# A change to a kernel

A Trainium2 kernel in raw Bass. Each change is traced through the code before it is run; then its result is given, and at the end why.

## The inputs

From the reference program:

~~~python
D_MODEL = 1024
BATCH = 1
SEQ = 256
DEPTH = 2
GRID_W = 64
N_HEADS = 16
HEAD_DIM = D_MODEL // N_HEADS
MAX_WIN_ROWS = 8
WIN_COLS = 16
COL_QBLOCK = 16
COL_BAND = COL_QBLOCK + WIN_COLS
NEG_INF = -1e30
CONV_WIDTH = 3
PEER_HEADS = 8
PEER_N_KEYS = 128
PEER_N_EXPERTS = PEER_N_KEYS * PEER_N_KEYS
PEER_TOPK = 16
PEER_KEY_DIM = 256
PEER_HALF_DIM = PEER_KEY_DIM // 2
PEER_TOK_CHUNK = 128
N_MIXERS = 2
RMS_EPS = 1e-6
HEAD_DIM_2 = 64
ROPE_THETA = 10000.0
NORM_EPS = 1e-6
Q_BLOCK = 128
NEG_INF_2 = -1e30
FORCE_SELECT = 1e9
NSA_HEADS = 8
NSA_KV_GROUPS = 2
NSA_HEADS_PER_GROUP = NSA_HEADS // NSA_KV_GROUPS
NSA_CMP_LEN = 32
NSA_CMP_STRIDE = 16
NSA_SEL_LEN = 64
NSA_SEL_TOPK = 16
NSA_WINDOW = 512
NSA_BRANCHES = 3
MOBA_HEADS = 8
MOBA_BLOCK = 256
MOBA_TOPK = 3
MEM_LEN = 256
MEM_HEADS = 4
RET_HEADS = 4
RET_QK_DIM = D_MODEL // RET_HEADS
RET_V_DIM = 2 * D_MODEL // RET_HEADS
RET_CHUNK = 128
NSA_Q_W = NSA_HEADS * HEAD_DIM_2
NSA_KV_W = NSA_KV_GROUPS * HEAD_DIM_2
def setup_inputs(seed=0):
    out = dict(first_inputs(seed))
    for name, value in second_inputs(seed + 1).items():
        if name != "x":
            out[name + "_2"] = value
    return out
def setup_inputs(seed=0):
    import zlib
    import numpy as np
    out = dict(_drawn_inputs(seed))
    spreads = {}
    factors = {'norm_ffn': 4.047,
     'l0_norm_g_2': 8.0,
     'l0_nsa_gate_b_2': 8.0,
     'l0_cmp_pe_k_2': 8.0,
     'l0_cmp_pe_v_2': 3.538,
     'l1_norm_g_2': 2.773,
     'l1_w_mem_kv_2': 3.07,
     'mem_norm_g_2': 8.0,
     'final_norm_g_2': 2.791}
    for name, (base, spread) in spreads.items():
        noise = np.random.default_rng([zlib.crc32(name.encode()), seed]).standard_normal(out[name].shape)
        drawn = base * np.exp(spread * noise) if base else spread * noise
        out[name] = jnp.asarray(drawn.astype(out[name].dtype))
    for name, factor in factors.items():
        out[name] = (out[name] * factor).astype(out[name].dtype)
    return out
~~~

## The kernel

This version passes the check below. Parts that the changes do not touch are left out, as marked.

~~~python
import math
from contextlib import ExitStack
import numpy as np
import concourse.bass as bass
from concourse import mybir
F32 = mybir.dt.float32
F32R = mybir.dt.float32r
BF16 = mybir.dt.bfloat16
U32 = mybir.dt.uint32
I32 = mybir.dt.int32
ALU = mybir.AluOpType
ACT = mybir.ActivationFunctionType
AX = mybir.AxisListType.X
P = 128
SEQ, D = 256, 1024
TT = SEQ // P
KT = D // P
CHUNK = 512
# ... lines 19 to 22 left out
NA_HEADS, HEAD = 16, 64
PEER_HEADS, N_KEYS, TOPK = 8, 128, 16
HP = 2 * PEER_HEADS
HK = PEER_HEADS * TOPK
# ... lines 27 to 41 left out
EVEN_W = _at
EVEN_OUT = 1280
ODD = {"rq": 0, "rk": 1024, "rv": 2048, "rz": 4096, "eq": 6144, "ez": 6400}
ODD_W = 6656
# ... lines 46 to 54 stand in the diff
P_QT, P_SC, P_KEYS, P_TOP = P_LOW, P_LOW + 4096, P_LOW + 8192, P_LOW + 10240
C_C, C_U, C_Y, C_YT = 2048, 4096, 8192, 10240
E_PROJ, E_T, E_ROPED = 0, 8752, 13872
E_NSA = 19968
# ... lines 59 to 65 left out
UNIT = 1024
UKT = 2
RAW, SPLIT = 4, 2
# ... lines 69 to 89 left out
        self.bank, self.turn, self.own = [], [], []
        self.filled, self.told = [0] * 8, [0] * 8
        self.next = {ring: 0 for ring in self.RINGS}
    def add(self, name, count=1, own=True, ring="all"):
        for _ in range(count):
            b = self.RINGS[ring][self.next[ring] % len(self.RINGS[ring])]
            self.next[ring] += 1
            self.at.setdefault(name, []).append(len(self.bank))
            self.bank.append(b)
            self.turn.append(self.filled[b])
            self.filled[b] += 1
            self.told[b] += own
            self.own.append(self.told[b] if own else None)
    def of(self, name, k=0):
        return self.at[name][k]
# ... lines 105 to 168 left out
def build(nc, d, out):
    ctx = ExitStack()
    with ctx:
        def sb(name, shape, dt=F32):
            return ctx.enter_context(nc.sbuf_tensor(name, shape, dt))
        sems = {}
        def sem(name):
            if name not in sems:
                sems[name] = ctx.enter_context(nc.semaphore(name))
            return sems[name]
# ... lines 179 to 187 left out
        resid = place("resid", [P, TT, D])
        xh, xl = place("xh", [P, KT, SEQ], F32R), place("xl", [P, KT, SEQ], F32R)
        raw = place("raw", [P, RAW, UNIT])
        wh, wl = place("wh", [P, SPLIT, UNIT], F32R), place("wl", [P, SPLIT, UNIT], F32R)
        arena = place("arena", [P, ARENA])
        aux = place("aux", [P, 7456])
        ident = place("ident", [P, P])
# ... lines 195 to 217 left out
        x_in = [xh, xl]
# ... lines 219 to 233 left out
        gh, gl = (place(n, [P, SPLIT, SEQ], F32R, at + k * 4 * SPLIT * SEQ) for k, n in enumerate(("gh", "gl")))
        assert at + 8 * SPLIT * SEQ <= place_of["ident"]
        banks = [ctx.enter_context(nc.psum_tensor(f"bank{b}", [P, 512], F32)) for b in range(8)]
# ... lines 237 to 244 left out
        def aux_view(off, *shape):
            n = math.prod(shape)
            names = "abcd"[:len(shape)]
            v = aux[:, off:off + n]
            if len(shape) == 1:
                return v
            return v.rearrange(f"p ({' '.join(names)}) -> p {' '.join(names)}",
                               **{c: s for c, s in zip(names[1:], shape[1:])})
        J = Jobs()
        units = []
        first_unit, chunk_end = {}, {}
# ... lines 256 to 289 left out
        for n in range(QKV_UNITS + 8):
            if n < QKV_UNITS and n % 4 == 0:
                J.add("qkv", 2, own=False, ring="projection")
            elif n == QKV_UNITS:
# ... lines 294 to 299 stand in the diff
                J.add(f"query{layer}", 2, own=False, ring="projection")
                if k == 0:
                    J.add(f"norm_peer{layer}", 2, ring=ring)
                elif k == ROWS_AFTER // 4:
# ... lines 304 to 310 stand in the diff
        J.add("norm_mem", 4, ring="projection"); J.add("mem0", 2, own=False, ring="projection")
        J.add("norm_even", 4, ring="other"); J.add("mem1", 2, own=False, ring="projection")
        OM = attention_order(MEM_HEADS)
# ... lines 314 to 340 left out
        def bank(j):
            return banks[J.bank[j]]
        filled = [sem(f"bank{b}_filled") for b in range(8)]
        read = [sem(f"bank{b}_read") for b in range(8)]
        def wait_filled(eng, j):
            if j in unit_of:
                eng.wait_ge(units_used, unit_of[j])
            else:
                eng.wait_ge(filled[J.bank[j]], J.own[j])
        def wait_read(eng, j):
            eng.wait_ge(read[J.bank[j]], J.turn[j] + 1)
        counts = {}
        def count(name):
            counts[name] = counts.get(name, 0) + 1
            return counts[name]
# ... lines 356 to 362 stand in the diff
        x_whole, x_high, x_low = sem("x_whole"), sem("x_high"), sem("x_low")
        extra_loaded = {n: sem(f"{n}_loaded") for n in ("bias0", "bias1", "bias2", "bias3", "keys", "cmpw", "decay", "gain", "mem", "masks", "lanes")}
        residual_ready = sem("residual_ready")
        RES = {n: i + 1 for i, n in enumerate(("wo", "peer0", "conv", "peer1", "between", "even", "odd"))}
        dve_step, act_step = sem("dve_step"), sem("act_step")
        squared, scale_ready = sem("norm_squared"), sem("norm_scale_ready")
        exponent = sem("exponent_set")
        summed, row_scale = sem("norm_summed"), sem("norm_row_scale")
        ret_shifted = sem("ret_variance_shifted")
        ret_var, ret_scale = sem("ret_variance"), sem("ret_scale")
        scores_shifted, weights_ready = sem("scores_shifted"), sem("weights_ready")
        top_ready, top_exp = sem("top_ready"), sem("top_exp")
        top_split = sem("choices_split")
        onehots, first_weighted = sem("onehots_ready"), sem("first_keys_weighted")
        rests_weighted = sem("first_keys_weighted_by_rests")
        products, weighted = sem("router_products"), sem("experts_weighted")
        held, late_weighted = sem("router_weights_held"), sem("late_experts_weighted")
        gelu_done = sem("gelu_done")
        g_high, g_low = sem("gated_high"), sem("gated_low")
        y_ready = sem("gated_y_ready")
        roped = sem("roped")
        cmp_ready, cmp_exp_in, cmp_exp = sem("cmp_ready"), sem("cmp_exp_in"), sem("cmp_exp")
        tables = sem("rope_tables")
        stored_out = sem("output_stored")
        nsa_gate = sem("nsa_gate")
        silu_done = sem("silu_done")
        ret_ready = sem("ret_scores_ready")
        conv_ready = sem("conv_ready")
        final_ready = sem("final_ready")
        gate_in = sem("gate_in")
        angle_ready = sem("angle_ready")
# ... lines 394 to 417 left out
        cmp_mask = aux_view(4096, 2, TT, 16)
        inv_freq = aux_view(4160, ROPES)
        cmp_small = aux_view(4320, 448)
        cosT, sinT, turns = aux_view(4768, TT, ROPES), aux_view(5088, TT, ROPES), aux_view(5408, TT, ROPES)
        trig = aux_view(4768, 2 * TT * ROPES)
        squares = aux_view(0, 4, 512)
# ... lines 424 to 429 stand in the diff
        EQ, EMQ, EMK, EEQ, EKS, EKW = 0, 4, 8, 12, 16, 18
        ev_proj = view(E_PROJ, TT, EVEN_W)
        od_proj = view(O_PROJ, TT, ODD_W)
# ... lines 433 to 456 left out
        na_q, na_k = view(L_QT, KT, SEQ), view(L_KT, KT, SEQ)
        na_v, na_o = view(L_V, TT, D), view(L_O, TT, D)
# ... lines 459 to 505 left out
        def top_out(t, i):
            return view(P_TOP, TT, 3, HK)[:, t, i, :]
        block = ctx.enter_context(nc.Block())
# ... lines 509 to 515 stand in the diff
                    sp.wait_ge(lo_ready, n - RAW + 1)
                dst = raw[:, n % RAW, 0:kts * cols].rearrange("p (k n) -> p k n", k=kts)
                sp.dma_start(dst, src).then_inc(landed[n % RAW], 16)
            n = 0
            while n < len(units):
# ... lines 521 to 525 left out
                for name in ("w_upT", "w_down"):
                    with sp.Fori(0, N_KEYS // RAW) as i:
                        for k in range(RAW):
                            sp.wait_ge(lo_ready, unit_wait(n + k - RAW + 1, i))
# ... lines 530 to 533 left out
            sp.wait_ge(final_ready, 1)
            for t in range(TT):
                sp.dma_start(out[t * P:(t + 1) * P, :], resid[:, t, :]).then_inc(stored_out, 16)
            sp.wait_ge(stored_out, 16 * TT)
        @block.gpsimd
        def _(pool):
            def const(dst, src):
                pool.dma_start(dst, src).then_inc(const_loaded, 16)
            pool.dma_start(ident[:], d["c_ident"]).then_inc(norm_loaded, 16)
            pool.dma_start(gains[:], d["gains"]).then_inc(norm_loaded, 16)
# ... lines 544 to 546 left out
            def row_scales(name):
# ... lines 548 to 551 left out
                if name in SCALES or name == "final":
                    pool.tensor_tensor(small[:, 6:8], small[:, 4:6], small[:, 58:60], ALU.pow).then_inc(row_scale, 1)
                    return
                summed_up(pool.tensor_tensor(small[:, 4:6], small[:, 4:6], small[:, 58:60], ALU.pow))
                if name == "between":
                    pool.tensor_scalar(small[:, 62:64], small[:, 4:6], math.sqrt(D), None, ALU.mult).then_inc(row_scale, 1)
                elif name == "even":
                    summed_up(pool.tensor_scalar(small[:, 4:6], small[:, 4:6], math.sqrt(D), None, ALU.mult))
                    pool.tensor_tensor(token, small[:, 4:6], small[:, 62:64], ALU.mult).then_inc(row_scale, 1)
                else:
                    pool.tensor_scalar(token, small[:, 4:6], math.sqrt(D), None, ALU.mult).then_inc(row_scale, 1)
# ... lines 563 to 576 left out
            for g in range(4):
                pool.wait_ge(units_used, 1 + 5 * g)
                pool.dma_start(na_bias[:, 4 * g:4 * g + 4], d["na_bias"][:, 4 * g:4 * g + 4])\
                    .then_inc(extra_loaded[f"bias{g}"], 16)
            def dump(name):
                if DEBUG:
                    pool.wait_ge(residual_ready, 4 * RES[name])
                    pool.dma_start(d["dbg"][RES[name] - 1], resid[:]).then_inc(sem("dbg"), 16)
            for layer, done in enumerate(("wo", "conv")):
# ... lines 586 to 591 left out
                if layer == 1:
# ... lines 593 to 597 left out
                    pool.wait_ge(units_used, first_unit["down1"] + HALF)
                    for t in range(TT):
                        pool.dma_start(view(0, TT, D)[:, t, :], d["mem"][t * P:(t + 1) * P, :])\
                            .then_inc(extra_loaded["mem"], 16)
# ... lines 602 to 621 left out
        def _(pe):
            at = [0]
            def take(name, k):
                j = J.of(name, k)
                assert j == at[0], (name, k, j, at[0])
                at[0] += 1
                if J.turn[j]:
                    pe.wait_ge(read[J.bank[j]], J.turn[j])
                return j
            def done(ins, j):
                ins.then_inc(filled[J.bank[j]], 1)
# ... lines 633 to 635 left out
            def norm(name, src=resid):
                for g in range(4):
                    j = take(f"norm_{name}", g)
                    t, k0 = g % 2, (g // 2) * 4
                    if g < 2:
                        pe.wait_ge(scale_ready, 2 * SCALES.index(name) + t + 1)
                    for k in range(4):
                        last = pe.matmul(bank(j)[:, k * P:(k + 1) * P], lhsT=src[:, t, (k0 + k) * P:(k0 + k + 1) * P],
                                         rhs=scale[:, t, :], start=True, stop=True)
                    done(last, j)
            def turn(name, after, groups):
# ... lines 647 to 656 stand in the diff
                for form in forms:
                    js = [take(name, k), take(name, k + 1)]
                    k += 2
                    for k0 in range(0, tiles, UKT):
                        n = unit[0]
                        cols = units[n][2]
                        if ready:
                            ready(k0)
                        w = [t[:, n % SPLIT, 0:UKT * cols].rearrange("p (k n) -> p k n", k=UKT) for t in (wh, wl)]
                        for part in range(2):
                            pe.wait_ge((hi_ready, lo_ready)[part], n + 1)
                            for kk in range(UKT):
                                kt = k0 + kk
                                for xp in range(2 - part):
                                    x = lhs[xp]
                                    flags = {"start": kt == 0 and part == 0 and xp == 0,
                                             "stop": kt == tiles - 1 and part == 1, "skip_group_check": True}
                                    for b in range(2):
                                        if form == "N":
                                            last = pe.matmul(bank(js[b])[:, 0:cols], lhsT=x[:, kt, b * P:(b + 1) * P],
                                                             rhs=w[part][:, kk, :], **flags)
                                        elif form == "T" or b == 0:
                                            for m in range(2):
                                                c0 = (2 * b + m) * P
                                                f = dict(flags, start=flags["start"] and m == 0)
                                                last = pe.matmul(bank(js[b])[:, m * SEQ:(m + 1) * SEQ],
                                                                 lhsT=w[part][:, kk, c0:c0 + P], rhs=x[:, kt, :], **f)
                                        else:
                                            for m in range(2):
                                                f = dict(flags, start=flags["start"] and m == 0)
                                                last = pe.matmul(bank(js[b])[:, m * 256:(m + 1) * 256],
                                                                 lhsT=x[:, kt, m * P:(m + 1) * P],
                                                                 rhs=w[part][:, kk, 256:512], **f)
                        last.then_inc(units_used, 1)
                        unit[0] += 1
                        after(k0 // UKT)
# ... lines 693 to 699 left out
            def project_in(name, lhs, order, after, ready):
                js = [take(name, k) for k in range(4)]
                tiles = max(u for c, u in order) * UKT + UKT
                for i, (c, u) in enumerate(order):
# ... lines 704 to 706 left out
                    for part in range(2):
                        pe.wait_ge((hi_ready, lo_ready)[part], n + 1)
# ... lines 709 to 715 left out
                    last.then_inc(units_used, 1)
                    unit[0] += 1
                    after(i)
            def attention(name, order, heads, base, some=None):
                for k in range(len(order)) if some is None else some:
# ... lines 721 to 733 left out
                    else:
                        wait_read(pe, J.of(name, order.index(("T", a))))
                        for t in range(TT):
                            n = key_tiles(family, t)
                            for kt in range(n):
                                last = pe.matmul(bank(j)[:, t * HEAD:(t + 1) * HEAD],
                                                 lhsT=turned_of(name, base + a)[:, weight_tiles(family).index((kt, t)), :],
                                                 rhs=v[kt], start=(kt == 0), stop=(kt == n - 1))
                    done(last, j)
            def peer(layer):
                for c in range(4):
                    def after(u):
# ... lines 746 to 756 stand in the diff
                pe.wait_ge(extra_loaded["keys"], 16 * (layer + 1))
                for k in range(8):
                    t, q = k // 4, k % 4
                    j = take(f"scores{layer}", k)
# ... lines 761 to 766 left out
                u0, d0 = first_unit[f"up{layer}"], first_unit[f"down{layer}"]
# ... lines 768 to 771 left out
                def up(t, i=0):
# ... lines 773 to 776 left out
                    for part in range(2):
                        pe.wait_ge((hi_ready, lo_ready)[part], unit_wait(n + 1, i))
# ... lines 779 to 782 left out
                    last.then_inc(units_used, 1)
                def down(t, i=0, start=False, stop=False):
                    n = d0 + t
                    g = [x[:, t % SPLIT, :] for x in (gh, gl)]
                    for part in range(2):
                        pe.wait_ge((hi_ready, lo_ready)[part], unit_wait(n + 1, i))
                        w = (wh, wl)[part][:, n % SPLIT, :]
                        for gp in range(2 - part):
                            if part == 0:
                                pe.wait_ge((g_high, g_low)[gp], unit_wait(N_KEYS * layer + t + 1, i))
                            for m in range(TT):
                                for h in range(2):
                                    last = pe.matmul(banks[4 + 2 * m + h][:, :], lhsT=g[gp][:, m * P:(m + 1) * P],
                                                     rhs=w[:, h * 512:(h + 1) * 512],
                                                     start=start and part == 0 and gp == 0, stop=stop and part == 1)
                    last.then_inc(units_used, 1)
# ... lines 799 to 832 left out
                with pe.Fori(1, HALF // 4) as i:
                    for k in range(4):
                        down(k, i)
                if layer == 1:
                    with pe.Fori(HALF // 4, 3 * HALF // 8) as i:
                        for k in range(4):
                            down(k, i)
                    norm("mem", view(0, TT, D))
# ... lines 841 to 848 stand in the diff
                    if kind == "even_T":
                        g = EVEN_T_TILES[k]
                        if EVEN_ROPED[k]:
# ... lines 852 to 924 left out
            def odd_steps(c, u):
                for kind, k in ODD_PLAN.get((c, u), ()):
# ... lines 927 to 945 left out
                    elif kind == "ret_O":
# ... lines 947 to 949 left out
                        for t in range(TT):
# ... lines 951 to 955 left out
                            done(last, j)
                    elif kind == "turn":
                        turn("odd", "even", (2, 3))
                    elif kind == "om":
# ... lines 960 to 967 stand in the diff
                        pe.wait_ge(const_loaded, 16 * N_CONST)
                        pe.wait_ge(norm_loaded, 16 * 2)
                    if a % 8 == 0 and kind in "SO":
                        for c in (0, 1) if kind == "S" else (2,):
                            for i in range(2):
                                wait_read(pe, J.of("qkv", 2 * (3 * (a // 8) + c) + i))
                    attention("na", NA, na_heads, head_base["na"], [k])
                for g in range(4):
                    if NA_JOINED[g] == n:
                        for a in range(4 * g, 4 * g + 4):
                            wait_read(pe, J.of("na", NA.index(("O", a))))
# ... lines 979 to 982 left out
            for c in range(6):
                project("qkv", "TTNTTN"[c], x_in, k=2 * c, ready=norm_parts("attn"), after=lambda u: na_unit(4 * c + u))
            def wo_unit(i):
                na_unit(QKV_UNITS + i)
                if QKV_UNITS + i == WO_TURN:
# ... lines 988 to 995 stand in the diff
            peer(1)
            def mem_unit(u):
                if u in (1, 2):
                    pe.wait_ge(residual_ready, 4 * RES["peer1"])
                    turn("even", "peer1", (2 * u - 2, 2 * u - 1))
# ... lines 1001 to 1007 left out
            for c in range(2):
                project("even_out", "N", ev_out, EVEN_OUT // P, k=2 * c, ready=lambda k0: split_ready("even_yT", k0 // 2 + 1),
                        after=lambda u: c == 1 and u == EVEN_TURN and turn("odd", "even", (0, 1)))
# ... lines 1011 to 1018 left out
        def _(act):
            def step(ins):
                ins.then_inc(act_step, 1)
                act.wait_ge(act_step, count("act"))
            def evac(dst, j, src=None, func=ACT.Copy, scale=1.0):
                wait_filled(act, j)
                act.activation(dst, bank(j)[:, :] if src is None else src, func, scale=scale).then_inc(read[J.bank[j]], 1)
                wait_read(act, j)
            issued = [0]
            def high(n, i=0):
                kts, cols = (1, UNIT) if units[n] is None else units[n][1:]
                act.wait_ge(landed[n % RAW], i * 16 + 16 * (n // RAW + 1))
                if n >= SPLIT:
                    act.wait_ge(units_used, unit_wait(n - SPLIT + 1, i))
                act.activation(wh[:, n % SPLIT, 0:kts * cols], raw[:, n % RAW, 0:kts * cols], ACT.Copy)\
                    .then_inc(hi_ready, 1)
            def highs(end, ahead=SPLIT):
                while issued[0] < min(end + ahead, len(units)):
                    high(issued[0])
                    issued[0] += 1
            def split_x(name, dst, count_=4, whole=None, some=None):
                for g in range(count_) if some is None else some:
# ... lines 1041 to 1046 left out
                    else:
                        act.wait_ge(x_whole, whole(g)[0])
                        act.activation(whole(g)[1], whole(g)[2], ACT.Copy).then_inc(x_high, 1)
            def norm_split(name, dst=x_in, some=None):
                t0 = SPLITS.index(name) * 4
                def whole(g):
                    t, k0 = g % 2, (g // 2) * 4
                    return (t0 + g + 1, dst[0][:, k0:k0 + 4, t * P:(t + 1) * P],
                            x_tmp[:, g].rearrange("p (k q) -> p k q", k=4))
# ... lines 1056 to 1062 stand in the diff
                highs(turned)
                norm_split(name, dst, (0, 1))
                highs(end - 1)
                for p in range(2):
                    squared_part(after, p)
# ... lines 1068 to 1072 left out
            def norm(src, ready, then=None):
                for p in range(4):
                    ready(p + 1)
                    c, t = p // 2, p % 2
                    act.activation(squares[:, p], src[:, t, c * 512:(c + 1) * 512], ACT.Square,
                                   accum_out=small[:, 2 * t + c:2 * t + c + 1]).then_inc(squared, 1)
                if then:
                    highs(first_unit[then])
# ... lines 1081 to 1095 left out
                        j, w = J.of(name, order.index(("T", a))), len(weight_tiles(family)) * P
                        evac(turned_of(name, n).rearrange("p a b -> p (a b)")[:, 0:w], j, bank(j)[:, 0:w])
            def peer(layer):
# ... lines 1099 to 1109 left out
                act.wait_ge(row_scale, ROW_SCALES.index(f"peer{layer}") + 1)
                for k in range(8):
                    t, q = k // 4, k % 4
                    evac(sc[:, t, 4 * q:4 * q + 4, :].rearrange("p a b -> p (a b)"), J.of(f"scores{layer}", k),
                         scale=token[:, t:t + 1])
                u0, d0 = first_unit[f"up{layer}"], first_unit[f"down{layer}"]
                assert issued[0] == u0 + SPLIT
                def gelu(t, i=0):
                    act.wait_ge(units_used, unit_wait(u0 + t + 1, i))
                    dst = acts[:, bass.ds(i * 4 + t, 1), :].rearrange("p a b -> p (a b)")
                    act.activation(dst, banks[t % 2][:, 0:SEQ], ACT.Gelu).then_inc(gelu_done, 1)
# ... lines 1121 to 1142 left out
                def weigh_first(q):
# ... lines 1144 to 1146 left out
                    for c in range(QUAD):
                        c0 = q * QUAD + c
                        ins = act.activation(first[:, q % FIRSTS, 0, c, :], onehot[:, q % RING, c, 0, :], ACT.Copy,
                                             scale=weight_high[:, c0:c0 + 1])
# ... lines 1151 to 1186 left out
                else:
# ... lines 1188 to 1191 left out
                    norm(view(0, TT, D), lambda p: act.wait_ge(extra_loaded["mem"], 16 * TT))
# ... lines 1193 to 1225 left out
            def odd_steps(c, u):
                for kind, k in ODD_PLAN.get((c, u), ()):
# ... lines 1228 to 1231 left out
                            else od_proj[:, :, ODD["ez"]:ODD["ez"] + 256]
                        act.activation(z, z, ACT.Silu).then_inc(silu_done, 1)
                    elif kind == "om":
# ... lines 1235 to 1260 stand in the diff
                    j, i = J.of("conv_in", 6 * h + k), 4 * h + 2 * k
                    highs(unit_of[j])
                    evac(cT[:, i:i + 2, :].rearrange("p a b -> p (a b)"), j)
                highs(unit_of[J.of("conv_in", 6 * h + 4)])
# ... lines 1265 to 1271 left out
            mem = first_unit["mem0"]
# ... lines 1273 to 1292 left out
            for c in range(len(EVEN_COLS) + 1):
                for u in range(KT // UKT):
                    if c < len(EVEN_COLS):
                        highs(first_unit["even_in"] + KT // UKT * c + u + 1)
                        if u == KT // UKT - 1:
                            c0, n = EVEN_COLS[c]
                            if c == 0:
                                act.wait_ge(row_scale, ROW_SCALES.index("even") + 1)
# ... lines 1301 to 1306 left out
            for c, cols in enumerate(ODD_CHUNKS):
                for u in range(KT // UKT):
                    highs(first_unit["odd_in"] + KT // UKT * c + u + 1)
                    if u == KT // UKT - 1:
                        if c == 0:
                            act.wait_ge(row_scale, ROW_SCALES.index("odd") + 1)
# ... lines 1313 to 1319 left out
        def _(dve):
            def step(ins):
                ins.then_inc(dve_step, 1)
                dve.wait_ge(dve_step, count("dve"))
# ... lines 1324 to 1326 left out
            def read_out(ins, j):
                ins.then_inc(read[J.bank[j]], 1)
                wait_read(dve, j)
            tt, ts, stt = dve.tensor_tensor, dve.tensor_scalar, dve.scalar_tensor_tensor
# ... lines 1331 to 1336 left out
            def lows(end, ahead=SPLIT):
                while issued[0] < min(end + ahead, len(units)):
                    low(issued[0])
                    issued[0] += 1
# ... lines 1341 to 1357 left out
            def whole(name, g):
                j = J.of(f"norm_{name}", g)
                k0 = (g // 2) * 4
                wait_filled(dve, j)
                gain = gains[:, NORMS.index(name), k0:k0 + 4].unsqueeze(2).to_broadcast([P, 4, P])
                tell(tt(turned(g), bank(j)[:, :].rearrange("p (k q) -> p k q", k=4), gain, ALU.mult),
                     x_whole, 4 * SPLITS.index(name) + g + 1)
                read_out(dve.nop(), j)
            def lower(name, g, dst):
                t, k0 = g % 2, (g // 2) * 4
                x0 = XG[name if name.startswith("rescaled") else f"norm_{name}"]
                dve.wait_ge(x_high, x0 + g + 1)
                tell(tt(dst[1][:, k0:k0 + 4, t * P:(t + 1) * P], turned(g),
                        dst[0][:, k0:k0 + 4, t * P:(t + 1) * P].bitcast(F32), ALU.subtract), x_low, x0 + g + 1)
            def rescale(layer, g):
                t, j = g % 2, J.of(f"rows{layer}")
                wait_filled(dve, j)
                rows = bank(j)[:, t * P:(t + 1) * P].unsqueeze(1).to_broadcast([P, 4, P])
# ... lines 1376 to 1393 left out
            def norm_parts(name, then=None, dst=x_in):
                whole(name, 0)
                whole(name, 1)
                lower(name, 0, dst)
                whole(name, 2)
                lower(name, 1, dst)
                if then:
                    lows(first_unit[then], 1)
                whole(name, 3)
                lower(name, 2, dst)
                lower(name, 3, dst)
                if then:
                    lows(first_unit[then], 2)
            def norm(name, then):
                norm_scale(name)
                norm_parts(name, then)
# ... lines 1410 to 1413 left out
            def updated(ins):
                tell(ins, residual_ready, count("residual"))
# ... lines 1416 to 1457 left out
            def peer(layer):
                u0, d0 = first_unit[f"up{layer}"], first_unit[f"down{layer}"]
# ... lines 1460 to 1470 left out
                done, tile = [0], [SPLIT]
# ... lines 1472 to 1491 left out
                part = scratch(5, HK)
# ... lines 1493 to 1597 left out
                def late_weigh(t):
# ... lines 1599 to 1602 left out
                    tt(a, late[:, t % 2, 0:n], a, ALU.mult).then_inc(late_weighted, 1)
                def gated_low(t, i=0):
                    dve.wait_ge(g_high, unit_wait(N_KEYS * layer + t + 1, i))
                    src = acts[:, bass.ds(i * 4 + t, 1), :].rearrange("p a b -> p (a b)")
                    tt(gl[:, t % SPLIT, :], src, gh[:, t % SPLIT, :].bitcast(F32), ALU.subtract).then_inc(g_low, 1)
# ... lines 1608 to 1631 left out
                else:
# ... lines 1633 to 1650 left out
                    step(tt(cosT, cosT, sinT, ALU.max))
                    tell(ts(cosT, cosT, -1.0, math.pi / 2, ALU.mult, ALU.add), angle_ready, 1)
                    gated_tiles(TRIG + 25, MEM_SQUARES)
                    norm_scale("mem")
                    gated_tiles(MEM_SQUARES, MEM_SPLIT)
# ... lines 1656 to 1672 stand in the diff
                             None, ALU.mult)
                read_out(ins, j)
            for n in range(QKV_UNITS + 8):
# ... lines 1676 to 1679 left out
                    attention("na", NA, na_heads, head_base["na"], lambda a: na_bias[:, a], 1.0, na_finish, [k])
                if n == WO_TURN - 1:
                    turnover("peer0", "wo", first_unit["qkv"] + WO_TURN, first_unit["qkv"] + WO_TURN, first_unit["query0"], x_raw)
# ... lines 1683 to 1693 stand in the diff
            peer(0)
# ... lines 1695 to 1703 stand in the diff
                    wait_read(dve, J.of("conv_in", 6 * h + k))
                    wait_filled(dve, j)
                    read_out(tt(u[:, i:i + 2, 1:SEQ + 1], cT[:, i:i + 2, :],
                                bank(j)[:, :].rearrange("p (a b) -> p a b", a=2), ALU.mult), j)
                for i in range(4):
                    k = 4 * h + i
# ... lines 1710 to 1715 stand in the diff
                    pair = y[:, 2 * g:2 * g + 2]
                    wait_filled(dve, j)
                    tell(tt(pair, pair, bank(j)[:, :].rearrange("p (a b) -> p a b", a=2), ALU.mult), conv_ready, g + 1)
                    read_out(dve.nop(), j)
# ... lines 1720 to 1727 left out
            mem = first_unit["mem0"]
# ... lines 1729 to 1774 left out
            def even_steps(c, u):
                for kind, k in EVEN_PLAN.get((c, u), ()):
# ... lines 1777 to 1794 left out
                    elif kind == "cmp_blocks":
                        j, kv, pe_sb = J.of("even_T", k), "vk"[k], (pe_v, pe_k)[k]
                        wait_filled(dve, j)
                        for r in range(2):
                            rows = slice(r * HEAD, (r + 1) * HEAD)
# ... lines 1800 to 2035 left out
~~~

## The check

Each version is built for the chip and then run in the instruction-level simulator with its race detector on. The run must end, and the outputs must be finite and agree with the reference within bounds. A version can fail by a data race, a semaphore race, a deadlock, NaN or inf, wrong values, a read of memory that it has not written, or a refusal by the build. The simulator fills memory that was never written with NaN and refuses most reads of bytes that still belong to an earlier tile.

## Change 1, to the kernel above

~~~diff
--- before.py
+++ after.py
@@ -46,9 +46,9 @@
 ODD_OUT = 2304
 NORMS = ("attn", "peer0", "conv", "peer1", "mem", "even", "odd", "between")
 SPLITS = ("attn", "peer0", "rescaled0", "conv", "peer1", "rescaled1", "mem", "even", "odd")
-SCALES = ("attn", "conv", "mem")
+SCALES = ("mem",)
 ROW_SCALES = ("attn", "peer0", "conv", "peer1", "mem", "between", "even", "odd", "final")
-WO_TURN, OUT_TURN, EVEN_TURN, ROWS_AFTER = 30, 1, 2, 7
+WO_TURN, OUT_TURN, EVEN_TURN, ROWS_AFTER, ROWS_EARLY = 30, 1, 2, 7, 2
 ARENA = 32768
 L_QT, L_KT, L_V, L_BIAS, L_O, L_OT = 0, 2048, 4096, 6144, 14336, 16384
 P_LOW = 16384
@@ -294,6 +294,7 @@
                 J.add("wo", 4, own=False, ring="projection")
             J.add("na", len(na_steps(n)), ring="other")
             J.add("na_oT", NA_JOINED.count(n), ring="other")
+            J.add("rows_attn", n == ROWS_EARLY, ring="other")
             J.add("norm_peer0", 2 * (n == WO_TURN), ring="other")
         def query_jobs(layer, ring):
             for k in range(4):
@@ -304,7 +305,10 @@
                     J.add(f"rows{layer}", ring="other")
             J.add(f"scores{layer}", 8, ring="other"); J.add(f"idxT{layer}", 2, ring="other")
         query_jobs(0, "other")
-        J.add("norm_conv", 4); J.add("conv_in", 12, own=False)
+        J.add("norm_conv", 2, ring="projection"); J.add("conv_in", 2, own=False, ring="other")
+        J.add("norm_conv", 2, ring="projection"); J.add("rows_conv", ring="other")
+        J.add("conv_in", 10, own=False, ring="projection")
+        J.next["projection"] += 2
         J.add("conv_out", 4, own=False, ring="other"); J.add("norm_peer1", 2, ring="projection")
         J.next["projection"] += 2
         query_jobs(1, "other")
@@ -356,7 +360,8 @@
         const_loaded = sem("const_loaded")
         N_CONST = 12
         norm_loaded = sem("identity_and_gains_loaded")
-        x_loaded = sem("x_loaded")
+        x_loaded = [sem(f"x{t}_loaded") for t in range(TT)]
+        half_done = sem("down_first_half_done")
         landed = [sem(f"raw{s}_landed") for s in range(RAW)]
         hi_ready, lo_ready = sem("unit_high_ready"), sem("unit_low_ready")
         units_used = sem("units_used")
@@ -424,6 +429,7 @@
         scale = aux_view(2048, TT, P)
         turn_squares = aux_view(5408, 4, 512)
         token = small[:, 60:62]
+        rows, rows_squared = aux_view(6144, SEQ), aux_view(6400, SEQ)
         x_tmp = aux_view(0, 4, 4 * P)
         acts = view(0, N_KEYS, SEQ)
         eT = view(E_T, 20, SEQ)
@@ -509,7 +515,7 @@
         @block.sync
         def _(sp):
             for t in range(TT):
-                sp.dma_start(resid[:, t, :], d["x"][t * P:(t + 1) * P, :]).then_inc(x_loaded, 16)
+                sp.dma_start(resid[:, t, :], d["x"][t * P:(t + 1) * P, :]).then_inc(x_loaded[t], 16)
             def load(n):
                 src, kts, cols = units[n]
                 if n >= RAW:
@@ -647,10 +653,21 @@
                 for g in groups:
                     j = take(f"norm_{name}", g)
                     t, k0 = g % 2, (g // 2) * 4
-                    pe.wait_ge(residual_ready, 4 * (RES[after] - 1) + g + 1)
+                    if after:
+                        pe.wait_ge(residual_ready, 4 * (RES[after] - 1) + g + 1)
+                    elif g == 0:
+                        pe.wait_ge(norm_loaded, 16 * 2)
+                    if not after:
+                        pe.wait_ge(x_loaded[t], 16)
                     for k in range(4):
                         last = pe.transpose(bank(j)[:, k * P:(k + 1) * P], resid[:, t, (k0 + k) * P:(k0 + k + 1) * P], ident[:])
                     done(last, j)
+            def turn_rows(job, name):
+                j = take(job, 0)
+                pe.wait_ge(row_scale, ROW_SCALES.index(name) + 1)
+                for t in range(TT):
+                    last = pe.transpose(bank(j)[:, t * P:(t + 1) * P], token[:, t:t + 1].to_broadcast([P, P]), ident[:])
+                done(last, j)
             def norm_parts(name):
                 return lambda k0: split_ready(f"norm_{name}", 2 if k0 < 4 else 4)
             def project(name, forms, lhs, tiles=KT, k=0, after=lambda u: None, ready=None):
@@ -746,11 +763,7 @@
                         if 4 * c + u == 0:
                             turn(f"peer{layer}", ("wo", "conv")[layer], (2, 3))
                         elif 4 * c + u == ROWS_AFTER:
-                            j = take(f"rows{layer}", 0)
-                            pe.wait_ge(row_scale, ROW_SCALES.index(f"peer{layer}") + 1)
-                            for t in range(TT):
-                                last = pe.transpose(bank(j)[:, t * P:(t + 1) * P], token[:, t:t + 1].to_broadcast([P, P]), ident[:])
-                            done(last, j)
+                            turn_rows(f"rows{layer}", f"peer{layer}")
                     project(f"query{layer}", "T", x_raw, k=2 * c, after=after, ready=norm_parts(f"peer{layer}"))
                 qT = view(P_QT, HP, SEQ)
                 keys = view(P_KEYS, HP, N_KEYS)
@@ -841,8 +854,28 @@
                 with pe.Fori((3 * HALF // 8) if layer else HALF // 4, N_KEYS // 4 - 1) as i:
                     for k in range(4):
                         down(k, i)
-                for t in range(N_KEYS - 4, N_KEYS):
-                    down(t, stop=(t == N_KEYS - 1))
+                for t in range(N_KEYS - 4, N_KEYS - 2):
+                    down(t)
+                pair = (N_KEYS - 2, N_KEYS - 1)
+                for h in range(2):
+                    for t in pair:
+                        g = [x[:, t % SPLIT, :] for x in (gh, gl)]
+                        for part in range(2):
+                            if h == 0:
+                                pe.wait_ge((hi_ready, lo_ready)[part], d0 + t + 1)
+                            w = (wh, wl)[part][:, (d0 + t) % SPLIT, :]
+                            for gp in range(2 - part):
+                                if h == 0 and part == 0:
+                                    pe.wait_ge((g_high, g_low)[gp], N_KEYS * layer + t + 1)
+                                for m in range(TT):
+                                    last = pe.matmul(banks[4 + 2 * m + h][:, :], lhsT=g[gp][:, m * P:(m + 1) * P],
+                                                     rhs=w[:, h * 512:(h + 1) * 512], start=False, stop=part == 1 and t == pair[1])
+                        if h == 1:
+                            last.then_inc(units_used, 1)
+                            if layer == 0 and t == pair[0]:
+                                turn("conv", "peer0", (0, 1))
+                        elif t == pair[1]:
+                            last.then_inc(half_done, 1)
                 unit[0] += 2 * N_KEYS
             def even_steps(c, u):
                 for kind, k in EVEN_PLAN.get((c, u), ()):
@@ -960,8 +993,10 @@
                         if k == 0:
                             wait_read(pe, J.of("odd_T", 8))
                         attention("om", OM, om_heads, head_base["om"], head_step(OM, k))
-            norm("attn")
+            turn("attn", None, range(4))
             def na_unit(n):
+                if n == ROWS_EARLY:
+                    turn_rows("rows_attn", "attn")
                 for k in na_steps(n):
                     kind, a = NA[k]
                     if (kind, a) == ("S", 0):
@@ -988,8 +1023,13 @@
                     turn("peer0", "wo", (0, 1))
             project_in("wo", na_out, WO_ORDER, wo_unit, lambda k0: split_ready("na_oT", k0 // 2 + 1))
             peer(0)
-            norm("conv")
-            project("conv_in", "TTTTTT", x_in, ready=norm_parts("conv"))
+            for c in range(6):
+                def conv_unit(u):
+                    if 4 * c + u == 0:
+                        turn("conv", "peer0", (2, 3))
+                    elif 4 * c + u == ROWS_EARLY:
+                        turn_rows("rows_conv", "conv")
+                project("conv_in", "T", x_in, k=2 * c, ready=norm_parts("conv"), after=conv_unit)
             for c in range(2):
                 project("conv_out", "N", conv_out, k=2 * c, ready=lambda k0: split_ready("conv", k0 // 2 + 1),
                         after=lambda u: c == 1 and u == OUT_TURN and turn("peer1", "conv", (0, 1)))
@@ -1056,7 +1096,10 @@
                 split_x(name if name.startswith("rescaled") else f"norm_{name}", dst, whole=whole, some=some)
             def squared_part(after, p):
                 c, t = p // 2, p % 2
-                act.wait_ge(residual_ready, 4 * (RES[after] - 1) + p + 1)
+                if after:
+                    act.wait_ge(residual_ready, 4 * (RES[after] - 1) + p + 1)
+                else:
+                    act.wait_ge(x_loaded[t], 16)
                 act.activation(turn_squares[:, p], resid[:, t, c * 512:(c + 1) * 512], ACT.Square,
                                accum_out=small[:, 2 * t + c:2 * t + c + 1]).then_inc(squared, 1)
             def turnover(name, after, turned, end, dst):
@@ -1235,26 +1278,37 @@
                         attention("om", OM, om_heads, head_base["om"], head_step(OM, k))
             def updated(name):
                 return lambda p: act.wait_ge(residual_ready, 4 * (RES[name] - 1) + p)
-            norm(resid, lambda p: act.wait_ge(x_loaded, 16 * TT), "qkv")
-            norm_split("attn")
+            norm_split("attn", some=(0, 1))
+            highs(first_unit["qkv"])
+            norm_split("attn", some=(2, 3))
+            for p in range(2):
+                squared_part(None, p)
+            highs(first_unit["qkv"] + 1)
+            for p in range(2, 4):
+                squared_part(None, p)
             for n in range(QKV_UNITS + 8):
                 highs(first_unit["qkv"] + n + 1)
                 c = n // 4
-                if n % 4 == 3 and c in (0, 3):
-                    for k in range(2):
-                        i = 4 * (c // 3) + 2 * k
-                        evac(na_q[:, i:i + 2, :].rearrange("p a b -> p (a b)"), J.of("qkv", 2 * c + k), scale=HEAD ** -0.5)
-                elif n % 4 == 3 and c in (2, 5):
+                if n % 4 == 3 and c in (2, 5):
+                    act.wait_ge(row_scale, ROW_SCALES.index("attn") + 1)
                     for t in range(TT):
-                        evac(na_v[:, t, c // 3 * CHUNK:(c // 3 + 1) * CHUNK], J.of("qkv", 2 * c + t))
+                        evac(na_v[:, t, c // 3 * CHUNK:(c // 3 + 1) * CHUNK], J.of("qkv", 2 * c + t), scale=token[:, t:t + 1])
                 attention("na", NA, na_heads, head_base["na"], na_steps(n))
                 split_x("na_oT", na_out, some=[g for g in range(4) if NA_JOINED[g] == n])
                 if n == WO_TURN - 1:
                     turnover("peer0", "wo", first_unit["qkv"] + WO_TURN, first_unit["query0"], x_raw)
                     break
             peer(0)
-            norm(resid, updated("peer0"), "conv_in")
-            norm_split("conv")
+            conv = first_unit["conv_in"]
+            highs(conv - 1)
+            norm_split("conv", some=(0, 1))
+            highs(conv)
+            for p in range(2):
+                squared_part("peer0", p)
+            highs(conv + 1)
+            norm_split("conv", some=(2, 3))
+            for p in range(2, 4):
+                squared_part("peer0", p)
             cT = view(C_C, KT, SEQ)
             for h in range(2):
                 for k in range(2):
@@ -1656,17 +1710,47 @@
                     norm_parts("mem", dst=mem_in_T)
                     gated_tiles(MEM_SPLIT, N_KEYS)
                 issued[0] = d0 + N_KEYS
+                def add_down(c, t):
+                    if c == 0:
+                        dve.wait_ge(half_done, layer + 1)
+                    else:
+                        dve.wait_ge(units_used, d0 + N_KEYS)
+                    r = resid[:, t, c * CHUNK:(c + 1) * CHUNK]
+                    updated(tt(r, banks[4 + 2 * t + c][:, :], r, ALU.add))
+                for t in range(TT):
+                    add_down(0, t)
+                if layer == 0:
+                    for g in range(2):
+                        whole("conv", g)
+                    for g in range(2):
+                        lower("conv", g, x_in)
+                lows(d0 + N_KEYS, 1)
+                add_down(1, 0)
                 if layer == 1:
-                    lows(first_unit["mem0"], 1)
-                dve.wait_ge(units_used, d0 + N_KEYS)
-                for c in range(2):
-                    for t in range(TT):
-                        r = resid[:, t, c * CHUNK:(c + 1) * CHUNK]
-                        updated(tt(r, banks[4 + 2 * t + c][:, :], r, ALU.add))
-                        if layer == 1 and c == t == 0:
-                            lows(first_unit["mem0"])
+                    lows(d0 + N_KEYS)
+                add_down(1, 1)
+                if layer == 0:
+                    lows(d0 + N_KEYS)
+                    for g in range(2, 4):
+                        whole("conv", g)
+                    for g in range(2, 4):
+                        lower("conv", g, x_in)
+            def row_copies(job):
+                j = J.of(job)
+                wait_filled(dve, j)
+                step(dve.tensor_copy(rows, bank(j)[:, 0:SEQ]))
+                read_out(dve.nop(), j)
             dve.wait_ge(norm_loaded, 16 * 2)
-            norm("attn", "qkv")
+            for g in range(2):
+                whole("attn", g)
+            for g in range(2):
+                lower("attn", g, x_in)
+            lows(first_unit["qkv"], 1)
+            for g in range(2, 4):
+                whole("attn", g)
+            lows(first_unit["qkv"], 2)
+            for g in range(2, 4):
+                lower("attn", g, x_in)
             def na_finish(a, j, r):
                 for t in range(TT):
                     ins = ts(na_o[:, t, a * HEAD:(a + 1) * HEAD], bank(j)[:, t * HEAD:(t + 1) * HEAD], r[:, t:t + 1],
@@ -1683,11 +1767,18 @@
                     break
                 lows(first_unit["qkv"] + n + 1)
                 c = n // 4
-                if n % 4 == 3 and c in (1, 4):
+                if n == ROWS_EARLY:
+                    row_copies("rows_attn")
+                if n % 4 == 3 and c in (0, 1, 3, 4):
+                    by_token = rows.unsqueeze(1).to_broadcast([P, 2, SEQ])
                     for k in range(2):
                         j, i = J.of("qkv", 2 * c + k), 4 * (c // 3) + 2 * k
                         wait_filled(dve, j)
-                        read_out(dve.tensor_copy(na_k[:, i:i + 2, :].rearrange("p a b -> p (a b)"), bank(j)[:, :]), j)
+                        pair = bank(j)[:, :].rearrange("p (a b) -> p a b", a=2)
+                        if c in (0, 3):
+                            read_out(stt(na_q[:, i:i + 2, :], pair, HEAD ** -0.5, by_token, ALU.mult, ALU.mult), j)
+                        else:
+                            read_out(tt(na_k[:, i:i + 2, :], pair, by_token, ALU.mult), j)
                 if n == 8:
                     dve.wait_ge(const_loaded, 16 * N_CONST)
                 split_low("na_oT", na_out, 4, [g for g in range(4) if NA_JOINED[g] == n])
@@ -1695,9 +1786,18 @@
             u = view(C_U, KT, SEQ + 2)
             step(dve.memset(u[:, :, 0:1], 0.0))
             step(dve.memset(u[:, :, SEQ + 1:SEQ + 2], 0.0))
-            norm("conv", "conv_in")
             cT, y = view(C_C, KT, SEQ), view(C_Y, KT, SEQ)
+            conv = first_unit["conv_in"]
+            lows(conv + ROWS_EARLY)
+            row_copies("rows_conv")
+            step(tt(rows_squared, rows, rows, ALU.mult))
+            by_token = rows.unsqueeze(1).to_broadcast([P, 2, SEQ])
             for h in range(2):
+                for k in range(2):
+                    lows(conv + 12 * h + 4 + k)
+                    wait_read(dve, J.of("conv_in", 6 * h + k))
+                    pair = cT[:, 4 * h + 2 * k:4 * h + 2 * k + 2, :]
+                    step(tt(pair, pair, rows_squared.unsqueeze(1).to_broadcast([P, 2, SEQ]), ALU.mult))
                 for k in range(2):
                     j, i = J.of("conv_in", 6 * h + 2 + k), 4 * h + 2 * k
                     lows(unit_of[j])
@@ -1710,6 +1810,9 @@
                     step(ts(y[:, k], u[:, k, 0:SEQ], convw[:, k, 0:1], None, ALU.mult))
                     for tap in (1, 2):
                         step(stt(y[:, k], u[:, k, tap:tap + SEQ], convw[:, k, tap:tap + 1], y[:, k], ALU.mult, ALU.add))
+                    if i % 2:
+                        pair = y[:, k - 1:k + 1]
+                        step(tt(pair, pair, by_token, ALU.mult))
                     lows(first_unit["conv_in"] + KT // UKT * (3 * h + 2) + i + 1)
                 for k in range(2):
                     g, j = 2 * h + k, J.of("conv_in", 6 * h + 4 + k)
~~~

### Trace

**1. Hunks in order.**
- Constants: `SCALES` keeps only "mem"; `ROWS_EARLY` = 2.
- Jobs: `rows_attn` joins ring "other". Conv becomes norm_conv×2 (projection), conv_in×2 (other), norm_conv×2 (projection), rows_conv (other), conv_in×10 (projection), then a skip of 2.
- Semaphores: `x_loaded` is split per t; `half_done` is new.
- Aux: `rows` at 6144..6400, `rows_squared` at 6400..6656.
- PE: `turn` accepts no `after`; `turn_rows` is new. The last down pair runs h=0 for both tiles, then h=1. Attn and conv use transposes.
- ACT: raw splits, squares into `turn_squares`, V scaled by `token`.
- DVE: `add_down` in four parts, row copies, q/k scaled by `rows`, `rows_squared` on cT, `rows` on y.

**2. Job order on PE.** Does `take` still meet its assert? Attn: four norm jobs, qkv 0 and 1, then `rows_attn` after unit 2. No head can start before q and k exist (unit 7), so `na_steps(2)` adds nothing in front. Conv: the peer takes norm_conv 0,1; c=0 takes conv_in 0,1; u=0 takes norm_conv 2,3; u=2 takes rows_conv; c=1 takes conv_in 2,3. This is the order of the `J.add` lines.

**3. Attn start.** PE waits `norm_loaded` 32 and `x_loaded[t]` 16. DVE multiplies by the gain, ACT splits, DVE lowers. ACT issues high 0 and 1, squares p=0,1, then high(2), which waits `units_used` 1; PE unit 0 needs only g=0,1, so it gets there. Squares p=2,3 let the pool raise `row_scale` to 1, and `turn_rows` proceeds after unit 2. No cycle in the printed lines; the pool body is left out.

**4. Scaling of q, k, v.** q and k columns are tokens, so `rows.unsqueeze(1)` fits [P,2,256]. V has tokens on partitions, so `token[:, t:t+1]` fits. Each DVE instruction has one PSUM tensor. PE's `wait_read` before S covers q now read by DVE, since it counts per bank and not per reader.

**5. Do `rows` and `turn_squares` collide?** `turn_squares` spans 5408..7456, so `rows` lies inside p=1. The writer chain is squares, pool, `row_scale`, PE transpose, DVE copy, so the copy follows the squares. The next squares wait on `residual_ready` of "wo" (or "conv"), raised by DVE after its last read of `rows`. Other tenants of those columns during attention are in omitted lines.

**6. Last down pair, waits.** h=0 covers t=126 and 127, with both gh/gl slots live (SPLIT=2). The tile 127 gate needs tile 125 released, which `down(125)` does. `half_done` is 1 in layer 0 and 2 in layer 1, matching `layer + 1`. Then h=1, t=126 increments `units_used`, and `turn("conv", "peer0", (0, 1))` waits for residual counts given by `add_down(0, 0)` and `add_down(0, 1)`, which need only `half_done`. There is no cycle here.

**7. Squares against gh/gl.** Could `squared_part("peer0", 0)` overwrite gated tiles while h=1 reads them? ACT first executes `highs(conv)`, whose high(conv+1) waits `units_used` ≥ conv, meaning every down unit is finished. That line closes it wherever gh sits under those columns.

**8. Banks of down.** `banks[4 + 2 * m + h]`: h=0 is banks 4 and 6, h=1 is 5 and 7. DVE reads 4, 6 while PE writes 5, 7. `norm_mem` (projection ring, four jobs) is taken while layer 1 accumulates in 4..7, so the projection ring must be banks 0..3 and "other" has the upper ones. norm_conv 0,1 thus avoids the accumulators.

**9. Who protects banks 5 and 7 from conv_in 0 and 1?** These jobs are in ring "other". `take` waits only `read[bank] >= turn`, and `add_down` increments `residual_ready`, not `read`. PE's waits before conv unit 0 are:
- `norm_parts("conv")(0)`: splits of g=0,1, produced by `lower("conv", 0..1)`. DVE issues these before `add_down(1, 0)`.
- `hi_ready` for unit conv: ACT's `highs(conv - 1)` issues it after `units_used` conv-1.
- `lo_ready`: `lows(d0 + N_KEYS, 1)`, also before `add_down(1, 0)`, and awaited only at part 1.

`add_down(1, 0)` itself waits `units_used` d0+128, the same event after which PE reaches conv unit 0. `turn("conv", "peer0", (2, 3))`, which waits on residual 3 and 4, comes after unit 0.

**10. Which banks are they?** Other-ring jobs before: 48 na + 4 + 1 + 2 + 2 + 1 + 8 + 2 = 68, so the positions are 0 and 1 of the ring. The ring tuple is left out. In consecutive order these are banks 4 and 5, and any neighbouring pair of that order includes 5 or 7. PE would then write bank 5 with start=True while DVE reads the down sum from it. The Trainium skill's PSUM page says a TensorE write and a VectorE read on one bank × quadrant at once is a collision that hardware does not arbitrate. Only an order that pairs 4 with 6 first would be safe. In the code before, `norm("conv")` waited for scales derived from all four residual parts; that wait went with the removed block.

**11. Rest of conv.** rows_conv needs all four squares, hence all adds. cT·r² times raw gives r²-scaled u; y·r times the raw gate completes it. DVE waits `wait_read` before scaling cT. `lows(conv + 4)` reaches low(conv+5), waiting unit conv+3, already fed. Projection advances 24+4+10+2 = 40 and other 71, congruent to the former 24 and 67 mod 4.

**12. Layer 1.** The adds keep order p=0..3; norm_even turns wait `4 * RES["peer1"]`, so its banks are safe.

**13. Weighing.** Values and waits otherwise agree. The one unclosed access is PE's first conv_in group in an upper bank before `add_down(1, ...)` has read it: no printed semaphore orders it, and only an unusual hidden ring order would avoid it. The forecast is a data race on PSUM bank 5, with that ring order as the main uncertainty.

Verdict before the run: it fails with a data race (chance of passing: 36 in 100).

### Result

The version failed with a data race.

~~~text
PsumBankConflict: PSUM bank conflict (core 0): DVE READ(bank5) and the earlier PE WRITE(bank5) both use PSUM bank 5, partitions 0-31, and nothing orders them: the earlier instruction is PE instruction #6610 and engine DVE is only synchronized with PE instructions through #6594.
Prior Instruction I-5676 :  PE Matmult out=[dt.float32@bank5_set+256:[[512, 128], [1, 256]]] in=[dt.float32r@xl_51_set+256:[[2048, 128], [1, 256]], dt.float32r@wh_53_set+896:[[2048, 128], [1, 128]]] start_tensor_calc=False stop_tensor_calc=False tile_size=(128, 128) tile_position=(0, 0) 
Current Instruction I-19355 : DVE TensorTensor wait:S[units_used]>=304 out=[dt.float32@resid_49_set+512:[[2048, 128], [1, 512]]] in=[dt.float32@bank5_set:[[512, 128], [1, 512]], dt.float32@resid_49_set+512:[[2048, 128], [1, 512]]] op=AluOpType.add  update:S[residual_ready]++1
~~~

## Trying a fix

Step 9 found this fault, and step 10 placed it in bank 5. The message pairs PE instruction #6610, a conv_in matmul, with DVE's `add_down(1, 0)` on `bank5`, synchronized only through #6594. A repair needs PE to wait for both second-half adds before `conv_in`.

~~~diff
--- before.py
+++ after.py
@@ -1024,4 +1024,5 @@
             project_in("wo", na_out, WO_ORDER, wo_unit, lambda k0: split_ready("na_oT", k0 // 2 + 1))
             peer(0)
+            pe.wait_ge(residual_ready, 4 * RES["peer0"])
             for c in range(6):
                 def conv_unit(u):
~~~

Count 8 of `residual_ready` follows the DVE reads of banks 4 to 7, so the first `conv_in` group cannot meet them. Those adds need the finished down units and the low part of unit conv, whose printed waits need no conv matmul, so no cycle is visible. `turn("conv", "peer0", (0, 1))` stays early. The chief risk is a later fault, in the aux columns or the router weights of omitted lines, that this stop hid. Chance of passing: 82 in 100.

The patched version passed the check.

The run confirms that a PE wait on the residual count orders the first conv group after DVE's adds; no chip ran the patched version. It cures the fault and gives up the overlap of conv unit 0 with the second-half adds. "A repair needs PE to wait for both second-half adds" is too strong: count 7 covers `bank5`. Count 8 also covers bank 7, a guard against the left-out ring order.

## Why change 1 failed

The rule is the Trainium skill's, on its PSUM page: two engines that access one bank × quadrant at once collide, and the hardware does not arbitrate. Before the change PE's `norm("conv")` waited for scales that rested on the whole updated residual. On a chip the result could be wrong, depending on timing: a collision, or `start=True` overwriting a sum not yet added.

The trace in hindsight. The forecast was right. Steps 9 and 10 decided it. A slip in step 9: "which waits on residual 3 and 4" gives parts of peer0; `4 * (RES[after] - 1) + g + 1` with RES 2 makes the values 7 and 8. The conclusion stands. Steps 8 and 10 rested on the left-out `RINGS`; the message settles that conv_in 1 lies in bank 5, so the order pairing 4 with 6 is ruled out. Step 3 rested on the left-out pool body and step 5 on unseen tenants of the aux columns; the patched version keeps those parts and passed in the simulator, which says nothing of a chip.

To carry over. When jobs move to another PSUM ring, or a norm that waited for the whole residual is split up, list the accumulators in those banks whose reader signals a different semaphore from the one the bank's next writer waits on. Check that some wait of the writer covers the last such read.
